# A change to a kernel

A Trainium2 kernel in Tile. Each change is traced through the code before it is run; then its result is given, and at the end why.

## The inputs

From the reference program:

~~~python
D_MODEL = 1024
BATCH = 1
SEQ = 256
DEPTH = 2
D_FF = 2816
N_EVEN = (DEPTH + 1) // 2
N_ODD = DEPTH // 2
N_ADA = 9
EPS = 1e-6
NEG_INF = -1e30
Q_BLOCK = 128
CONV_WIDTH = 512
CONV_GROUPS = 8
CONV_TAPS = 3
MLA_HEADS = 8
MLA_NOPE = 64
MLA_ROPE = 32
MLA_V = 64
Q_LORA = 256
KV_LORA = 128
ROPE_THETA = 10000.0
HY_IN = 3 * CONV_WIDTH + Q_LORA + KV_LORA + MLA_ROPE
HY_MIX = CONV_WIDTH + MLA_HEADS * MLA_V
NSA_HEADS = 16
NSA_KV_HEADS = 2
NSA_GROUP = NSA_HEADS // NSA_KV_HEADS
NSA_DK = 64
CMP_BLOCK = 32
CMP_STRIDE = 16
CMP_HID = 128
SLC_BLOCK = 64
N_SEL = 8
WINDOW = 512
FORCE_SCORE = 1e4
NSA_KV_W = 2 * NSA_KV_HEADS * NSA_DK
NSA_IN = NSA_HEADS * NSA_DK + 3 * NSA_KV_W + 3 * NSA_HEADS
HEAD_DIM = 64
MEM_DIM = D_MODEL // 4
MEM_HEADS = MEM_DIM // HEAD_DIM
MEM_LEN = 256
FOX_DIM = D_MODEL - MEM_DIM
FOX_HEADS = FOX_DIM // HEAD_DIM
CONV_DIM = D_MODEL - MEM_DIM
CONV_WIDTH_2 = 31
D_FF_2 = ((8 * D_MODEL // 3 + 127) // 128) * 128
N_EXPERTS = 8
TOP_K = 2
DEPTH_3 = 1
def setup_inputs(seed=0):
    out = dict(first_inputs(seed))
    for name, value in second_inputs(seed + 1).items():
        if name != "x":
            out[name + "_2"] = value
    for name, value in third_inputs(seed + 2).items():
        if name != "x":
            out[name + "_3"] = value
    return out
def setup_inputs(seed=0):
    import zlib
    import numpy as np
    out = dict(_drawn_inputs(seed))
    spreads = {}
    factors = {'hy_q_norm': 7.921,
     'hy_kv_norm': 8.0,
     'nsa_cmp_pe': 3.291,
     'nsa_gate_b': 6.179,
     'norm_mix_2': 4.004,
     'norm_mem_2': 8.0,
     'g_mq_2': 8.0,
     'g_mk_2': 8.0,
     'fox_g_q_2': 5.473,
     'fox_g_k_2': 4.301,
     'conv_b_in_2': 5.188,
     'conv_ln_g_2': 2.843,
     'conv_ln_b_2': 3.45,
     'q_norm_g_3': 5.06,
     'k_norm_g_3': 4.608,
     'norm_xattn_g_3': 6.756,
     'norm_mem_g_3': 4.302,
     'xq_norm_g_3': 7.039,
     'xk_norm_g_3': 6.845,
     'conv_b_3': 36.603,
     'norm_ffn_g_3': 3.67}
    for name, (base, spread) in spreads.items():
        noise = np.random.default_rng([zlib.crc32(name.encode()), seed]).standard_normal(out[name].shape)
        drawn = base * np.exp(spread * noise) if base else spread * noise
        out[name] = __import__('jax').numpy.asarray(drawn.astype(out[name].dtype))
    for name, factor in factors.items():
        out[name] = (out[name] * factor).astype(out[name].dtype)
    return out
~~~

## The kernel

This version passes the check below. Parts that the changes do not touch are left out, as marked.

~~~python
import math
from contextlib import ExitStack
import numpy as np
import concourse.bass as bass
import concourse.tile as tile
from concourse import mybir
from concourse.bass import ds
from concourse.masks import make_identity
F32 = mybir.dt.float32
F32R = mybir.dt.float32r
BF = mybir.dt.bfloat16
I32 = mybir.dt.int32
AF = mybir.ActivationFunctionType
OP = mybir.AluOpType
AX = mybir.AxisListType
PSUM = bass.MemoryType.PSUM
P = 128
D = 1024
KD = D // P
S = 256
FF = 2816
EPS = 1e-6
# ... lines 23 to 26 left out
class Packed:
    def __init__(self, nc, shapes):
# ... lines 29 to 32 left out
        for key, (shape, dtype) in shapes.items():
            n = int(np.prod(shape))
            self.aps[key] = nc.dram_tensor(f"w_{key}", (n,), mybir.dt.from_np(np.dtype(dtype)),
# ... lines 36 to 49 left out
        for key, (shape, dtype) in self.shapes.items():
# ... lines 51 to 64 left out
    first, cols = [], []
# ... lines 66 to 82 left out
        cols.append((n, 8, lambda a, n=n: chunked(a[n + "_3"][0])))
# ... lines 84 to 133 left out
class Norm:
    def __init__(self, bd, x, a, b, dst, inplace=False):
        self.bd, self.x, self.a, self.b, self.dst = bd, x, a, b, dst
        self.ss = [None, None]
        self.xn = list(x) if inplace else [None, None]
        self.inplace = inplace
    def ready(self):
        if callable(self.a):
            self.a, self.b = self.a()
    def stats(self, t, n):
# ... lines 144 to 148 left out
        sl = slice(n * 512, (n + 1) * 512)
# ... lines 150 to 155 left out
        nc.vector.tensor_scalar(v, v, EPS, None, op0=OP.add)
        return bd.rsqrt(bd.small(1, tag="r"), v, 1)
    def scale(self, t, act=False):
        bd, nc = self.bd, self.bd.nc
        r = self.factor(t)
        for n in range(2):
            sl = slice(n * 512, (n + 1) * 512)
# ... lines 163 to 166 left out
    def turn(self, t, halves=(0, 1)):
        bd, nc = self.bd, self.bd.nc
        a, b = self.a, self.b
        sl = slice(t * P, (t + 1) * P)
        hs = []
        for i in halves:
# ... lines 173 to 176 left out
            hv = bd.tmp().rearrange("p (c q) -> p c q", q=P)
# ... lines 178 to 180 left out
            else:
                for c in range(4):
# ... lines 183 to 186 left out
                    else:
                        nc.scalar.activation(hv[:, c], p[:, c * P:(c + 1) * P], AF.Identity, scale=a[:, k:k + 1],
                                             bias=b[:, k:k + 1])
            hs.append((c0, hv))
        for c0, hv in hs:
            bd.store_split((self.dst[0][:, c0:c0 + 4, sl], self.dst[1][:, c0:c0 + 4, sl]), hv)
    def all(self, t, act=False):
        for n in range(2):
            self.stats(t, n)
        self.scale(t, act)
class Twice(Norm):
    def ready(self):
        super().ready()
        self.g = self.bd.final_gains()
    def stats(self, t, n):
# ... lines 202 to 205 left out
        sl = slice(n * 512, (n + 1) * 512)
        x, y, ss = self.x[t][:, sl], self.xn[t][:, sl], self.ss[t]
        nc.vector.tensor_tensor(y, x, self.g[:, sl], op=OP.mult)
        nc.scalar.activation(bd.tmp(), x, AF.Square, accum_out=ss[:, n:n + 1])
        nc.scalar.activation(bd.tmp(), y, AF.Square, accum_out=ss[:, 2 + n:3 + n])
    def scale(self, t, act=False):
        bd, nc = self.bd, self.bd.nc
        v, ss = bd.small(2, tag="lnv"), self.ss[t]
# ... lines 214 to 218 left out
        for i, dst in enumerate((self.x[t], self.xn[t])):
            for n in range(2):
                sl = slice(n * 512, (n + 1) * 512)
                nc.vector.tensor_scalar(dst[:, sl], self.xn[t][:, sl], r[:, i:i + 1], None, op0=OP.mult)
class Router(Norm):
# ... lines 224 to 227 left out
    def scale(self, t, act=False):
        nc, g = self.bd.nc, self.g
        r = self.factor(t)
        for n in range(2):
            sl = slice(n * 512, (n + 1) * 512)
            nc.vector.scalar_tensor_tensor(self.xn[t][:, sl], self.x[t][:, sl], r, g[:, sl], op0=OP.mult, op1=OP.mult)
    def turn(self, t):
        bd, nc = self.bd, self.bd.nc
        zt = []
        for c in range(0, KD, 4):
            p = bd.transposes(self.xn[t][:, c * P:], 4)
            z = bd.tmp().rearrange("p (c q) -> p c q", q=P)
            (nc.scalar.copy if c else nc.vector.tensor_copy)(z, p)
            zt += [z[:, k] for k in range(4)]
        lp = bd.ps()
        for k, z in enumerate(zt):
            bd.mm(lp[:, :8], z, self.wr[:, k], k == 0, k == KD - 1)
# ... lines 245 to 254 left out
class Build:
    RAW, PART, SPLIT = 6, 1024, 4
    ON_DVE = (31, 31, 31, 4, 0, 0)
    def __init__(self, tc, pk, consts, out, stop=None, start=None, plan=None):
        self.tc, self.nc, self.pk, self.consts, self.result = tc, tc.nc, pk, consts, out
        self.stop, self.start = stop, start
        self.nid = 0
        self.plan, self.record = plan, []
        self.asked = self.loaded = self.cut = self.freed = 0
# ... lines 264 to 270 stand in the diff
        self.cp = ctx.enter_context(tc.tile_pool(name="cp", bufs=1))
        self.wp = ctx.enter_context(tc.tile_pool(name="wp", bufs=self.SPLIT))
        self.tp = ctx.enter_context(tc.tile_pool(name="tp", bufs=4))
        self.sp = ctx.enter_context(tc.tile_pool(name="sp", bufs=2))
        self.hp = ctx.enter_context(tc.tile_pool(name="hp", bufs=1))
        self.pp = ctx.enter_context(tc.tile_pool(name="pp", bufs=8, space=PSUM))
    def name(self, s):
        self.nid += 1
        return f"{s}_{self.nid}"
    def const(self, shape, dt, n):
        return self.cp.tile(shape, dt, tag=n, name=n)
    def tmp(self, cols=512, dt=F32, tag="tmp", bufs=None):
        kw = {} if bufs is None else {"bufs": bufs}
        return self.tp.tile([P, cols], dt, tag=tag, name=self.name(tag), **kw)
    def small(self, cols=32, dt=F32, tag="sm", bufs=2):
        return self.sp.tile([P, cols], dt, tag=tag + str(cols), name=self.name(tag), bufs=bufs)
    def ps(self):
        return self.pp.tile([P, 512], F32, tag="ps", name=self.name("ps"))
    def tile(self, pool, shape, tag, bufs=1, dt=F32):
        return pool.tile(shape, dt, tag=tag, name=self.name(tag), bufs=bufs)
    def setup(self):
        nc = self.nc
        self.x = self.const([P, 2, D], F32, "x")
# ... lines 294 to 303 left out
    def load_x(self):
        for t in range(2):
            self.nc.sync.dma_start(self.x[:, t], self.pk.flat("x", t * P * D, [[D, P], [1, D]]))
    def load(self, n, pool):
        a = self.consts[n]
        t = pool.tile(list(a.shape), F32, tag="tmp" if pool is self.tp else n, name=self.name(n))
        self.nc.gpsimd.dma_start(t, a)
        return t
    def load_row(self, key, off, n, pool, rows=P):
# ... lines 313 to 315 left out
    def load_cols(self, i, pool):
        width = sum(w for _, w, _ in COLS[i])
# ... lines 318 to 320 left out
        for n, w, _ in COLS[i]:
            self.off[n] = (o, w)
            o += w
    def col(self, n, i=None, w=1):
        o, width = self.off[n]
        return self.pcol[:, o:o + width] if i is None else self.pcol[:, o + i:o + i + w]
    def defer(self, f, wait=0):
        self.pending.append((f, wait))
    def run_pending(self, last=False):
        fs, self.pending = self.pending, []
        for f, wait in fs:
            if wait and not last:
                self.pending.append((f, wait - 1))
            else:
                f()
    def feed(self, n=1):
        for _ in range(min(n, len(self.fill))):
# ... lines 338 to 340 left out
            self.feed()
    def background(self, n=1):
        for _ in range(min(n, len(self.bg))):
            self.bg.pop(0)()
    def parts(self, n):
        return [(o, min(o + self.PART, n)) for o in range(0, n, self.PART)]
    def fetch(self, item, c0, c1):
        key, gather, n, _ = item
        t = self.wp.tile([P, self.PART], F32, tag="raw", name=self.name("raw"), bufs=self.RAW)
# ... lines 350 to 356 stand in the diff
            lim = self.freed + self.SPLIT - (0 if want is not None else spare)
            raw = self.raws.get(self.cut)
            if cut and raw and len(raw) == len(self.parts(self.plan[self.cut][2])) and self.cut < lim and \
                    (want is None or self.cut <= want):
# ... lines 361 to 367 stand in the diff
                if len(raw) == len(ps):
                    self.loaded += 1
            else:
                return
    def wtile(self, key, idx, k0, k1, cols):
        w = sum(c1 - c0 for c0, c1 in cols)
        n = (k1 - k0) * w
        assert n <= 2048
        if self.late:
            self.free(0, spare=0)
        i = self.asked
        self.asked += 1
        if self.plan is None:
            item = (key, wpiece(idx, k0, k1, cols), n, w)
            self.record.append(item)
            return self.split([self.fetch(item, *c) for c in self.parts(n)], n, w)
        assert self.plan[i][0] == key and self.plan[i][2:] == (n, w)
        self.pump(i)
        assert self.cut > i, (key, self.cut, i, self.freed)
        return self.ready.pop(i)
    def free(self, n=1, quiet=False, spare=1):
        n, self.late = n + self.late, 0
        self.freed += n
        self.pump(spare=spare)
        self.owed += n * self.rate
        if not quiet:
            n = min(int(self.owed), n + 1)
            self.owed -= n
            self.background(n)
    def split(self, parts, n, w, pool=None):
        nc = self.nc
        pool = pool or self.wp
        h = pool.tile([P, 2048], F32R, tag="wh", name=self.name("wh"))
        l = pool.tile([P, 2048], F32R, tag="wl", name=self.name("wl"))
        o = 0
        for t in parts:
            c = slice(o, o + t.shape[1])
# ... lines 405 to 410 stand in the diff
    def token_gemm(self, ps, xs, w, first, last):
        wh, wl = w
        for k, (a, b) in enumerate(xs):
            self.mm(ps, a, wh[:, k], first and k == 0, False)
            self.mm(ps, a, wl[:, k], False, False)
            self.mm(ps, b, wh[:, k], False, last and k == len(xs) - 1)
    def chunks(self, xs, k0=0, k1=None):
        k1 = xs[0].shape[1] if k1 is None else k1
        return [(xs[0][:, k], xs[1][:, k]) for k in range(k0, k1)]
    def of(self, xs, t, k0, k1):
        return [tuple(v[:, t * P:(t + 1) * P] for v in c) for c in xs[k0:k1]]
    def gemm(self, xs, groups, skew=False, half=None):
        kc = len(xs)
        outs, tiles = [], []
        for key, idx, cols in groups:
            w = sum(c1 - c0 for c0, c1 in cols)
            step = min(kc, 2048 // w)
            ps = [self.ps()[:, :w] for _ in range(2)]
            outs.append(ps)
            for k0 in range(0, kc, step):
                tiles.append((ps, key, idx, k0, min(kc, k0 + step), cols))
        if skew:
            ws = [self.wtile(key, idx, k0, k1, cols) for _, key, idx, k0, k1, cols in tiles]
        for t in range(2 if skew else 1):
            for i, (ps, key, idx, k0, k1, cols) in enumerate(tiles):
                if skew and i == len(tiles) - 1:
                    self.run_pending()
                w = ws[i] if skew else self.wtile(key, idx, k0, k1, cols)
                for u in ([t] if skew else range(2)):
                    self.token_gemm(ps[u], self.of(xs, u, k0, k1), w, k0 == 0, k1 == kc)
# ... lines 441 to 443 left out
                elif not skew or t == 1:
# ... lines 445 to 452 left out
        tiles = [(k0, k0 + 4, self.wtile(key, idx, k0, k0 + 4, cols)) for k0 in range(0, kc, 4)]
# ... lines 454 to 465 left out
    def out_steps(self, xs, key, idx, norm=None, gate=None, held=3):
        kc = len(xs)
        tiles = [(k, min(k + 2, kc)) for k in range(0, kc, 2)]
        held = min(held, len(tiles))
# ... lines 470 to 472 left out
        if gate is not None:
            gate = gate()
# ... lines 475 to 485 left out
        for i, (k0, k1) in enumerate(tiles[:-held]):
# ... lines 487 to 493 left out
            if i == 2 and gate is not None:
                row, gate = gate(), None
        ws = []
        for n in range(2):
# ... lines 498 to 503 left out
            if n == 0:
                self.run_pending()
                self.pump(spare=0)
                if gate is not None:
                    row, gate = gate(), None
# ... lines 509 to 527 left out
        for _ in self.out_steps(*args):
            pass
    def rsqrt(self, out, v, n):
# ... lines 531 to 535 left out
        a = self.small(32, F32, "rqa")[:, :n]
        if n == 1:
            h = self.small(n, F32, "rqh")
# ... lines 539 to 550 left out
    def rstd(self, x, n, junk):
        nc = self.nc
        ss = self.small(1, tag="ss")
        nc.scalar.activation(junk, x, AF.Square, accum_out=ss)
        v = self.small(1, tag="v")
        nc.vector.tensor_scalar(v, ss, 1.0 / n, EPS, op0=OP.mult, op1=OP.add)
        return self.rsqrt(self.small(1, tag="r"), v, 1)
    def store_split(self, hl, src):
        h, l = hl
        self.nc.scalar.copy(h, src)
        self.nc.vector.tensor_tensor(l, src, h.bitcast(F32), op=OP.subtract)
    def pair(self, pool, shape, tag, bufs=1):
        return tuple(pool.tile(shape, F32R, tag=tag + x, name=self.name(tag + x), bufs=bufs) for x in "hl")
    def norm(self, a, b=None):
        self.hT = self.pair(self.hp, [P, KD, S], "hT")
        return Norm(self, [self.x[:, t] for t in range(2)], a, b, self.hT)
    def ada_setup(self):
        nc = self.nc
        self.cact = self.tile(self.fp, [P, D], "cact")
# ... lines 570 to 586 stand in the diff
            self.aux_next += 1
    def ada(self, l, m):
        nc = self.nc
        while len(self.aux) < 2 and self.aux_next < self.aux_last:
            self.ada_load()
        t = self.aux.pop(0)
        c = self.mod[l][:, m:m + 1]
# ... lines 594 to 600 stand in the diff
        while self.ada_done < 72 * l + 8 * j + 8:
            self.background()
        return self.mod[l][:, 8 * j:8 * j + 8]
    def ada_norm(self, l, i):
        def gains():
            sh, sc = self.need(l, 3 * i), self.need(l, 3 * i + 1)
            a = self.small(8, tag="mg")
            self.nc.vector.scalar_tensor_tensor(a, sc, 1.0, self.col(f"norm_g{l}{i}"), op0=OP.add, op1=OP.mult)
            return a, sh
        return self.norm(gains)
    def ada_gate(self, l, i, factor):
        nc = self.nc
        g = self.need(l, 3 * i + 2)
        r = self.tile(self.fp, [P, D], "row")
        rv = r.rearrange("p (c q) -> p c q", q=P)
        for n in range(2):
            c = slice(4 * n, 4 * n + 4)
            nc.vector.tensor_tensor(rv[:, c], self.ident[:, None, :].to_broadcast([P, 4, P]),
                                    g[:, c, None].to_broadcast([P, 4, P]), op=OP.mult)
        def spread():
            for n in range(2):
                p = self.ps()
                sl = slice(n * 512, (n + 1) * 512)
                self.mm(p, self.ones, r[:, sl], True, True)
                nc.scalar.activation(r[:, sl], p, AF.Copy, scale=factor)
            return r
        return spread
    def add_rows(self, t, n, ps, gate=None):
        nc = self.nc
        x = self.x[:, t, n * 512:(n + 1) * 512]
        if gate is not None:
            y = self.tmp()
# ... lines 633 to 642 stand in the diff
                nc.scalar.activation(sa[:, :n], pa, AF.Silu)
# ... lines 644 to 650 stand in the diff
                    finish(t, pa[t], pb[t], 512, 4 * j)
            if ka == kb:
                pc, = self.gemm(xs, [(ka, ia, [(a0 + 2560, a0 + FF), (b0 + 2560, b0 + FF)])])
                pa, pb = [p[:, :256] for p in pc], [p[:, 256:] for p in pc]
            else:
                pa, pb = self.gemm(xs, [(k, i, [(o + 2560, o + FF)]) for k, i, o in ((ka, ia, a0), (kb, ib, b0))])
            for t in range(2):
                finish(t, pa[t], pb[t], 256, 20)
            self.out_gemm(self.chunks(gs), kd, idn, norm, gate)
    def transposes(self, src, n, w=P, rows=P):
        p = self.ps()
        for c in range(n):
            self.nc.tensor.transpose(p[:w, c * rows:(c + 1) * rows], src[:, c * w:(c + 1) * w],
                                     self.ident[:rows, :rows])
        return p[:w, :n * rows].rearrange("p (c q) -> p c q", q=rows)
    def turn_split(self, src, n, t, xs, c0):
        sl = slice(t * P, (t + 1) * P)
        for c in range(0, n, 4):
            m = min(4, n - c)
            p = self.transposes(src[:, c * P:], m)
            self.store_split(tuple(v[:, c0 + c:c0 + c + m, sl] for v in xs), p)
# ... lines 672 to 676 left out
    def attend_steps(self, pool, jobs):
# ... lines 678 to 688 left out
        def scores(u):
            nk, causal = u["nk"], u["job"]["causal"]
            s = u["s"] = self.ps()
            m, scale, bank = len(u["sub"]), u["job"]["scale"], u["bank"]
# ... lines 693 to 696 left out
            for i in range(0, m, w):
                q, k, _ = u["sub"][i]
# ... lines 699 to 713 left out
            for i in range(m):
                nc.scalar.activation(e[:, i * nk:(i + 1) * nk], s[:, i * nk:(i + 1) * nk], AF.Exp, bias=mx[:, i:i + 1],
                                     scale=scale, accum_out=bank["sums"][:, u["g"] + i:u["g"] + i + 1])
        def turn(u, i):
            n = len(u["sub"]) * u["nk"] // P
            p = self.transposes(u["e"], n)
            et = self.tile(pool, [P, 512], "et", 3)
            u["et"] = et[:, :n * P].rearrange("p (c q) -> p c q", q=P)
            if i % 2:
                nc.scalar.copy(u["et"], p)
            else:
                nc.vector.tensor_copy(u["et"], p)
        def values(u):
            bank, dv, nb = u["bank"], u["job"]["dv"], u["nk"] // P
            if bank["o"] is None:
                bank["o"] = self.ps()
            for i, (_, _, v) in enumerate(u["sub"]):
                c = (u["g"] + i) * dv
                for b in range(nb):
                    self.mm(bank["o"][:, c:c + dv], u["et"][:, i * nb + b], v(b), b == 0, b == nb - 1)
            if u["end"]:
                n, sums, h0 = bank["n"], bank["sums"], bank["h0"]
                r = self.small(n, tag="rec")
                if u["job"].get("guard"):
                    nc.vector.tensor_scalar(sums, sums, 1e-20, None, op0=OP.max)
                nc.vector.reciprocal(r, sums)
                u["job"]["out"](h0, h0 + n, bank["o"][:, :n * dv].rearrange("p (h d) -> p h d", d=dv), r)
# ... lines 741 to 756 left out
        for _, f in late:
# ... lines 758 to 764 left out
    def attend_out(self, pool, jobs, xs, key, idx, norm=None, gate=None):
        self.out = self.out_steps(xs, key, idx, norm, gate, 4)
        self.attend(pool, jobs)
        for _ in self.out:
# ... lines 769 to 791 left out
        return self.rsqrt(self.small(m, tag="hr"), v, m)
# ... lines 793 to 838 left out
    def memory_rows(self, key):
        ms = [self.tmp(D, F32, "xn", 2) for _ in range(2)]
# ... lines 841 to 851 left out
        xs = self.chunks(hT)
        for g, cols in groups:
# ... lines 854 to 865 left out
    def memory_2(self, n):
        nc = self.nc
        for i in range(2):
            k = self.kept[i][:, :512]
            v = self.kept[i][:, 512:]
            def finish(_, ps, i=i, k=k, v=v):
                kt, vt = self.tmp(), self.tmp()
                for t in range(2):
                    nc.scalar.copy(vt[:, t * S:(t + 1) * S], ps[t][:, S:])
                nc.gpsimd.dma_start(v, vt)
                ys = self.head_norm([p[:, :S] for p in ps], 4)
                def turn():
                    for t in range(2):
                        self.head_T(ys[t], 4, self.col(f"g_mk{i}"), kt.rearrange("p (j q) -> p j q", j=2), t)
                    nc.gpsimd.dma_start(k, kt)
                self.defer(turn, 1)
# ... lines 882 to 886 left out
    def memory_3(self, n):
        nc = self.nc
        def finish(g, ps):
            for t, y in enumerate(self.cross_norm(ps)):
                def turn(t=t, y=y):
                    k = self.tmp()
                    self.cross_T(y, "xk_norm_g", k.rearrange("p (c q) -> p c q", c=4), 0, 0)
                    d = self.kept3[:, g * D:(g + 1) * D].rearrange("p (c q) -> p c q", c=4)
                    nc.gpsimd.dma_start(d[:, :, t * P:(t + 1) * P], k.rearrange("p (c q) -> p c q", c=4))
                self.defer(turn, 1)
# ... lines 897 to 903 left out
    def memory_3_values(self):
        nc = self.nc
        hT = self.pair(self.hp, [P, KD, S], "hT")
# ... lines 907 to 909 left out
        def finish(g, ps):
            for t in range(2):
                v = self.tmp()
                (nc.scalar.copy if t else nc.vector.tensor_copy)(v, ps[t])
                o = 2 * D + t * D + g * 512
                nc.gpsimd.dma_start(self.kept3[:, o:o + 512], v)
# ... lines 916 to 918 left out
    def memories(self, *which):
        for i in which:
            if i == 2:
                steps = self.memory_3_values()
            else:
# ... lines 924 to 927 left out
                steps = f(n)
# ... lines 929 to 945 left out
    def cross_norm(self, xs):
# ... lines 947 to 949 left out
        for k, x in enumerate(xs):
            y = self.tmp()
            for h in range(2):
                o, i, s = y[:, h * 256:(h + 1) * 256], x[:, h * 256:(h + 1) * 256], r[:, 2 * k + h:2 * k + h + 1]
                if h:
                    nc.scalar.activation(o, i, AF.Copy, scale=s)
# ... lines 956 to 959 left out
    def cross_T(self, y, g, dst, c0, t):
        p = self.transposes(y, 4)
        d = dst[:, c0:c0 + 4, t * P:(t + 1) * P]
        if t:
            for c in range(4):
                self.nc.scalar.activation(d[:, c], p[:, c], AF.Copy, scale=self.col(g, c % 2))
        else:
            self.nc.vector.tensor_tensor(d.rearrange("p (h c) q -> p h c q", c=2), p.rearrange("p (h c) q -> p h c q", c=2),
                                         self.col(g, 0, 2)[:, None, :, None].to_broadcast([P, 2, 2, P]), op=OP.mult)
    def memory_kv(self, i, pool):
        st = self.tile(pool, [P, 2, 2, S], "mkv")
        self.nc.gpsimd.dma_start(st.rearrange("p j t q -> p (j t q)"), self.kept[i])
        return st[:, 0], st[:, 1]
    def memory_job(self, t, mq, mk, mv, o, done=None):
        row = lambda h: slice((h // 2) * 64, (h // 2) * 64 + 64)
        heads = [(mq[row(h), h % 2, t * P:(t + 1) * P], mk[row(h), h % 2], lambda b, h=h: mv[:, b, h * 64:(h + 1) * 64])
                 for h in range(4)]
        return {"t": t, "heads": heads, "scale": 0.125, "causal": False, "dv": 64, "out": self.scaled_out(o, 64),
                "done": done}
# ... lines 979 to 985 stand in the diff
        xs = self.chunks(self.hT)
        with ExitStack() as ctx:
            outer = ctx.enter_context(tc.tile_pool(name=self.name("hy"), bufs=1))
            conv = self.pair(outer, [P, 4, S], "conv")
            qT = self.tile(outer, [96, 8, S], "qT")
            kT = self.tile(outer, [96, 8, S], "kT")
            v = self.tile(outer, [P, 2, 8, 64], "v")
            with tc.tile_pool(name=self.name("hyi"), bufs=1) as pool:
# ... lines 994 to 996 left out
                ms = self.small(4, tag="ms")
                cn = [self.tmp() for _ in range(2)]
                parts = (slice(0, 256), slice(256, 384))
                for t in range(2):
                    for j, c in enumerate(parts):
                        nc.scalar.activation(cn[t][:, c], low[t][:, c], AF.Square, accum_out=ms[:, 2 * j + t:2 * j + t + 1])
                for j, n in enumerate((256, 128)):
                    nc.vector.tensor_scalar(ms[:, 2 * j:2 * j + 2], ms[:, 2 * j:2 * j + 2], 1 / n, EPS, op0=OP.mult, op1=OP.add)
                r = self.rsqrt(self.small(4, tag="msr"), ms, 4)
                for t in range(2):
                    for j, c in enumerate(parts):
                        rt = r[:, 2 * j + t:2 * j + t + 1]
                        if j:
                            nc.scalar.activation(cn[t][:, c], low[t][:, c], AF.Copy, scale=rt)
                        else:
                            nc.vector.tensor_scalar(cn[t][:, c], low[t][:, c], rt, None, op0=OP.mult)
                    nc.scalar.copy(cn[t][:, 384:416], low[t][:, 384:416])
# ... lines 1014 to 1016 left out
                def turn():
                    for t in range(2):
                        p = self.transposes(cn[t], 3)
                        h = self.tmp()
                        for c in range(3):
                            g = self.col("hy_q_norm", c) if c < 2 else self.col("hy_kv_norm", 0)
                            nc.scalar.activation(h[:, c * P:(c + 1) * P], p[:, c], AF.Copy, scale=g)
                        sl = slice(t * P, (t + 1) * P)
                        self.store_split((cs[0][:, :, sl], cs[1][:, :, sl]),
                                         h[:, :384].rearrange("p (c q) -> p c q", q=P))
# ... lines 1027 to 1065 left out
            with tc.tile_pool(name=self.name("hya"), bufs=1) as pool:
# ... lines 1067 to 1075 left out
    def nsa(self, norm):
        tc, nc = self.tc, self.nc
        xs = self.chunks(self.hT)
        with ExitStack() as ctx:
            outer = ctx.enter_context(tc.tile_pool(name=self.name("ns"), bufs=1))
# ... lines 1081 to 1093 left out
            with tc.tile_pool(name=self.name("nsi"), bufs=1) as pool:
# ... lines 1095 to 1099 left out
                def keys(j, t, src):
                    y = (self.tmp() if j else self.tile(pool, [P, 512], "ks", 2))[:, :S].rearrange("p (g i d) -> p g i d", g=2, i=2)
                    nc.vector.tensor_copy(y, src.rearrange("p (g d) -> p g d", g=2)[:, :, None, :].to_broadcast([P, 2, 2, 64]))
                    def turn():
                        p = self.transposes(y.rearrange("p g i d -> p (g i d)"), 2)
                        nc.vector.tensor_copy(kT[:64, j, :, 0, t * P:(t + 1) * P], p[:64])
                        nc.scalar.copy(kT[64:, j, :, 1, t * P:(t + 1) * P], p[64:])
# ... lines 1107 to 1134 left out
                steps = self.compress(cw, blk, w2, kc, vc, own)
# ... lines 1136 to 1150 left out
            with tc.tile_pool(name=self.name("nsa"), bufs=1) as pool:
# ... lines 1152 to 1155 left out
                    o = self.fp.tile([P, D], F32, tag="aux", name=self.name("o"), bufs=3)
# ... lines 1157 to 1183 left out
        last, self.aux_last = self.aux_last, 0
        while self.aux:
            self.background()
        self.aux_last = last
        return [self.compress_weight(b) for b in range(3)]
    def compress_weight(self, b):
        w = self.fp.tile([P, D], F32, tag="aux", name=self.name("cw"), bufs=3)
# ... lines 1191 to 1203 left out
        nc.scalar.activation(e, hid, AF.Exp, scale=-1.0)
# ... lines 1205 to 1234 left out
        nc.scalar.activation(e, e, AF.Exp, scale=0.125)
# ... lines 1236 to 1252 left out
    def fox(self, norm):
        tc, nc = self.tc, self.nc
        xs = self.chunks(self.hT)
        with ExitStack() as ctx:
            outer = ctx.enter_context(tc.tile_pool(name=self.name("fx"), bufs=1))
# ... lines 1258 to 1262 left out
            with tc.tile_pool(name=self.name("fxi"), bufs=1) as pool:
# ... lines 1264 to 1297 left out
                def turn(y, dst, g, t):
                    f = y.rearrange("p h d -> p (h d)")
                    for h in range(0, 12, 4):
                        tr = self.transposes(f[:, h * 66:], 4, 66)
                        d = dst[:, h:h + 4, t * P:(t + 1) * P]
                        if h == 4:
                            nc.vector.tensor_scalar(d, tr, g, None, op0=OP.mult)
                        else:
                            nc.scalar.activation(d, tr, AF.Copy, scale=g)
# ... lines 1307 to 1349 left out
    def conformer(self, norm):
        tc, nc = self.tc, self.nc
        xs = self.chunks(self.hT)
        with ExitStack() as ctx:
            outer = ctx.enter_context(tc.tile_pool(name=self.name("cf"), bufs=1))
# ... lines 1355 to 1410 left out
                def turn():
                    b = [self.ps() for _ in range(2)]
                    for t in range(2):
                        for i in range(4):
                            o = (i // 2) * S + t * P
                            nc.tensor.transpose(b[i % 2][:, o:o + P], ys[t][:, i * P:(i + 1) * P], self.ident)
                    for c in range(2):
                        glu(4 + c, b[c][:, :S], b[c][:, S:])
                    for t in range(2):
                        self.head_T(ms[t], 4, self.col("g_mq1"), mq, t)
                    self.refill(self.attend_steps(pool, jobs), 10)
# ... lines 1422 to 1491 left out
        gate, pos = (self.tile(outer, [P, 2, 8], n) for n in ("gat", "pos"))
        most = self.tile(outer, [P, 1], "most", dt=I32)
        lg, rank, mask = rt.lg, rt.rank, rt.mask
        with tc.tile_pool(name=self.name("rt"), bufs=1) as pool:
# ... lines 1496 to 1526 left out
    def gather(self, pool, zs, slot, pos, mask, gate, n, bufs=2):
# ... lines 1528 to 1532 left out
        of = oh.bitcast(F32)
# ... lines 1534 to 1557 left out
        steps = [hot] + [lambda k=k: chunk(k) for k in range(KD)] + [back]
        return (xt, sg, ot), steps
    def experts(self, pool, todo, hooks=None):
# ... lines 1561 to 1563 left out
        def up(e, j):
            xs, _, _, weights = todo[e]
# ... lines 1566 to 1579 left out
            def turn():
                self.store_split(hs, self.transposes(g, 4))
            self.defer(turn)
        def down(e, j):
# ... lines 1584 to 1593 left out
            if j == 6:
                _, sg, ot, _ = todo[e]
# ... lines 1596 to 1615 left out
    def moe(self):
        tc, nc = self.tc, self.nc
        with ExitStack() as ctx:
            outer = ctx.enter_context(tc.tile_pool(name=self.name("moe"), bufs=1))
            slot = self.load("slot", outer)
            zs, mask, gate, pos, most = self.route(outer)
            with tc.tile_pool(name=self.name("moi"), bufs=1) as pool:
                todo, hooks = [], {}
                def prepare(e0):
                    es = (e0, e0 + 1)
                    (xt, sg, ot), steps = self.gather(pool, zs, slot, *([a[:, :, e] for e in es] for a in (pos, mask, gate)), 2)
                    for i, e in enumerate(es):
# ... lines 1628 to 1632 left out
                        sl = slice(i * P, (i + 1) * P)
# ... lines 1634 to 1636 left out
                steps = prepare(0)
# ... lines 1638 to 1642 left out
                for e0 in (2, 4, 6):
                    def first(e0=e0):
                        steps = prepare(e0)
# ... lines 1646 to 1667 left out
                        t = self.tile(pool, [P, c1 - c0], "raw", 2)
# ... lines 1669 to 1690 left out
                ys.append(self.tile(pool, [P, 512], "py", 2))
# ... lines 1692 to 1704 left out
    def third_mix(self, norm):
        tc, nc = self.tc, self.nc
        xs = self.chunks(self.hT)
        with ExitStack() as ctx:
            outer = ctx.enter_context(tc.tile_pool(name=self.name("tm"), bufs=1))
# ... lines 1710 to 1713 left out
            with tc.tile_pool(name=self.name("tmi"), bufs=1) as pool:
# ... lines 1715 to 1725 left out
                def half(t, ps):
                    r = self.head_rstd(ps, 8, 64)
                    for i, dst in enumerate((qT, kT)):
# ... lines 1729 to 1739 left out
                        def turn(z=z, dst=dst):
                            nc.scalar.copy(dst[:, :, t * P:(t + 1) * P], self.transposes(z.rearrange("p h d -> p (h d)"), 4))
# ... lines 1742 to 1744 left out
                steps = self.pooling(pu, mix, pool, means)
# ... lines 1746 to 1751 left out
            with tc.tile_pool(name=self.name("tma"), bufs=1) as pool:
# ... lines 1753 to 1761 left out
    def cross(self, norm):
        tc, nc = self.tc, self.nc
        xs = self.chunks(self.hT)
        with ExitStack() as ctx:
            outer = ctx.enter_context(tc.tile_pool(name=self.name("xa"), bufs=1))
# ... lines 1767 to 1771 left out
            def half(t, ps):
                for i, y in enumerate(self.cross_norm(ps)):
                    def turn(i=i, y=y):
                        self.cross_T(y, "xq_norm_g", qT, 4 * i, t)
# ... lines 1776 to 1781 left out
            with tc.tile_pool(name=self.name("xaa"), bufs=1) as pool:
# ... lines 1783 to 1792 left out
    def conv_ffn(self):
        tc, nc = self.tc, self.nc
        xs = self.chunks(self.hT)
        with tc.tile_pool(name=self.name("cff"), bufs=1) as pool:
            gs = self.pair(pool, [P, FF // P, S], "gT")
            cols = lambda j: [(o + j * 256, o + j * 256 + 256) for o in (0, FF)]
            def finish(j, ps):
                ys = {}
                for c in range(2):
                    for half in range(2):
                        f, p = 22 * half + 2 * j + c, ps[half][:, c * S:(c + 1) * S]
                        y = ys[c, half] = self.tile(pool, [P, S], "cy", 4)
                        nc.scalar.activation(y, p, AF.Identity, scale=self.col("conv_w3", 88 + f), bias=self.col("conv_b3", f))
                        for k in (1, 0):
                            n = 2 - k
                            nc.vector.scalar_tensor_tensor(y[:, n:], p[:, :S - n], self.col("conv_w3", 44 * k + f), y[:, n:],
                                                           op0=OP.mult, op1=OP.add)
                for c in range(2):
                    a, b = ys[c, 0], ys[c, 1]
                    nc.scalar.activation(a, a, AF.Silu)
                    nc.vector.tensor_tensor(a, a, b, op=OP.mult)
                    self.store_split((gs[0][:, 2 * j + c], gs[1][:, 2 * j + c]), a)
            for j, p in enumerate(self.gemm(xs, [("w_up_3", 0, cols(j)) for j in range(2)], True)):
# ... lines 1816 to 1818 left out
                def turn(j=j, ys=ys):
                    ps = [self.ps() for _ in range(2)]
                    for t in range(2):
                        for i in range(4):
                            o = (i % 2) * S + t * P
                            nc.tensor.transpose(ps[i // 2][:, o:o + P], ys[t][:, i * P:(i + 1) * P], self.ident)
                    finish(j, ps)
                self.defer(turn, j)
            for j in range(2, FF // 256):
                ps = [self.ps() for _ in range(2)]
                outs = [ps[half][:, c * S:(c + 1) * S] for half in range(2) for c in range(2)]
                self.channel_gemm(xs, "w_up_3", 0, cols(j), outs)
                finish(j, ps)
            self.out_gemm(self.chunks(gs), "w_down_3", 0)
    def final_gains(self):
        self.need(1, 8)
        g = self.fp.tile([P, D], F32, tag="aux", name="final_g", bufs=3)
        self.nc.gpsimd.dma_start(g, self.pk.flat("final_g", 0, [[0, P], [1, D]]))
        return g
    def second_norm(self):
        if not self.block:
            return self.norm(self.col("norm_mix0"))
        self.hT = self.pair(self.hp, [P, KD, S], "hT")
        def gains():
            a = self.small(8, tag="mg")
            self.nc.vector.tensor_copy(a, self.col("norm_mix0"))
            return a, None
        return Twice(self, [self.x[:, t] for t in range(2)], gains, None, self.hT)
    def whole_norm(self, n):
        n.ready()
        n.all(0)
        for half in range(2):
            n.stats(1, half)
        n.turn(0)
# ... lines 1853 to 1874 stand in the diff
                sl = slice(n * 512, (n + 1) * 512)
                self.nc.sync.dma_start(self.result[t * P:(t + 1) * P, sl], self.x[:, t, sl])
    def run(self):
        nc, tc = self.nc, self.tc
        norms = {"x01": lambda: self.ada_norm(0, 0), "x02": lambda: self.ada_norm(0, 1), "x03": lambda: self.ada_norm(0, 2),
                 "x11": lambda: self.ada_norm(1, 0), "x12": lambda: self.ada_norm(1, 1), "x13": lambda: self.ada_norm(1, 2),
                 "y01": self.second_norm, "y02": lambda: self.norm(self.col("norm_ffn0")),
                 "y11": lambda: self.norm(self.col("norm_mix1")), "y12": self.router,
                 "z1": lambda: self.norm(self.col("norm_mix_g")),
                 "z2": lambda: self.norm(self.col("norm_xattn_g")), "z3": lambda: self.norm(self.col("norm_ffn_g"))}
        first = [("x01", lambda n: self.first_ffn(0, 0, n)), ("x02", self.hybrid), ("x03", lambda n: self.first_ffn(0, 2, n)),
# ... lines 1886 to 1888 left out
        order = [n for n, _ in first + others]
        alone = {"z1", self.start} - {None, "x01"}
        self.done, self.block = False, self.start in order[:6] or self.start is None
        def go(steps):
            for n, f in steps:
                if self.start is not None and n != self.start:
# ... lines 1895 to 1903 left out
        none = lambda: None
        with ExitStack() as ctx:
            self.pools(ctx)
            ctx.enter_context(tc.manual_schedule())
            self.dp = ctx.enter_context(tc.tile_pool(name="dp", bufs=1, space=bass.MemoryType.DRAM))
            self.kept = [self.dp.tile([P, D], F32, tag=f"m{i}", name=f"kept{i}") for i in range(2)]
            self.kept_h = [self.dp.tile([P, KD * S], F32, tag=f"h{i}", name=f"kept_h{i}") for i in range(2)]
            self.kept3 = self.dp.tile([P, 4 * D], F32, tag="m3", name="kept3")
# ... lines 1912 to 1920 stand in the diff
                if self.start in order[5:]:
                    self.memories(0)
                go(first)
            with tc.tile_pool(name="op", bufs=1) as pool:
                self.load_cols(1, pool)
                if self.start in order[7:]:
                    self.memories(1)
                if self.start in order[9:]:
                    self.memories(2)
                go(others[:2])
                with tc.tile_pool(name="rp", bufs=1) as self.rp:
                    go(others[2:4])
                go(others[4:])
                self.run_pending()
                self.dump()
_INS = ['x', 'c', 'positions', 'ada_w', 'ada_b', 'norm_g', 'final_g', 'ff_w13', 'ff_w2', 'hy_w_in', 'hy_conv_w',
# ... lines 1937 to 1944 left out
def trace(nc, inputs, plan, stop=None, dbg=None):
# ... lines 1946 to 1948 left out
    for i in range(2):
        consts[f"pcol{i}"] = np.concatenate([f(inputs) for _, _, f in COLS[i]], 1)
    aps = {n: nc.dram_tensor(f"k_{n}", a.shape, mybir.dt.from_np(a.dtype), kind="ExternalInput").ap()
           for n, a in consts.items()}
    out = nc.dram_tensor("out", (S, D), F32, kind="ExternalOutput").ap()
    with tile.TileContext(nc) as tc:
        b = Build(tc, pk, aps, out, stop, dbg, plan)
# ... lines 1956 to 1961 left out
def build(nc, inputs, stop=None, dbg=None):
    import concourse.bacc as bacc
    plan = trace(bacc.Bacc("TRN2", target_bir_lowering=False, num_devices=1), inputs, None, stop, dbg)
# ... lines 1965 to 1973 left out
~~~

## The check

Each version is built for the chip and then run in the instruction-level simulator with its race detector on. The run must end, and the outputs must be finite and agree with the reference within bounds. A version can fail by a data race, a semaphore race, a deadlock, NaN or inf, wrong values, a read of memory that it has not written, or a refusal by the build. The simulator fills memory that was never written with NaN and refuses most reads of bytes that still belong to an earlier tile. Tile gives a tile its slot at its first write; tiles of one tag take their slots in the order in which the code first writes them, while other ready work may be reordered; a deadlock over slots is found when the kernel is built.

## Change 1, to the kernel above

~~~diff
--- before.py
+++ after.py
@@ -264,7 +264,7 @@
         self.raws, self.ready = {}, {}
         self.bg, self.pending, self.fill = [], [], []
         self.owed = self.rate = self.late = 0
-        self.out = self.early = None
+        self.out = self.early = self.between = None
         self.on_pool = False
     def pools(self, ctx):
         tc = self.tc
@@ -350,7 +350,7 @@
         src = self.pk.take(key, P, c1 - c0, lambda a: gather(a).reshape(P, n)[:, c0:c1])
         self.nc.sync.dma_start(t[:, :c1 - c0], src)
         return t[:, :c1 - c0]
-    def pump(self, want=None, spare=1, cut=True):
+    def pump(self, want=None, spare=1, cut=True, room=RAW):
         if self.plan is None:
             return
         while True:
@@ -361,7 +361,7 @@
                 del self.raws[self.cut]
                 self.ready[self.cut] = self.split(raw, *self.plan[self.cut][2:4])
                 self.cut += 1
-            elif self.loaded < len(self.plan) and sum(map(len, self.raws.values())) < self.RAW:
+            elif self.loaded < len(self.plan) and sum(map(len, self.raws.values())) < room:
                 item, raw = self.plan[self.loaded], self.raws.setdefault(self.loaded, [])
                 ps = self.parts(item[2])
                 raw.append(self.fetch(item, *ps[len(raw)]))
@@ -405,6 +405,9 @@
             nc.scalar.copy(h[:, c], t)
             (nc.gpsimd if self.on_pool else nc.vector).tensor_tensor(l[:, c], t, h[:, c].bitcast(F32), op=OP.subtract)
             o = c.stop
+            if self.between is not None:
+                f, self.between = self.between, None
+                f()
         return (h[:, :n].rearrange("p (k w) -> p k w", w=w), l[:, :n].rearrange("p (k w) -> p k w", w=w))
     def mm(self, out, lhsT, rhs, start, stop):
         self.nc.tensor.matmul(out, lhsT, rhs, start=start, stop=stop)
@@ -570,17 +573,16 @@
         nc.sync.dma_start(self.cact, self.pk.flat("c", 0, [[0, P], [1, D]]))
         nc.scalar.activation(self.cact, self.cact, AF.Silu)
         self.mod = [self.tile(self.fp, [P, 72], f"mod{l}") for l in range(2)]
-        self.bg = [lambda l=l, m=m: self.ada(l, m) for l in range(2) for j in (0, 1, 2, 3, 4, 5, 6, 7, 8)
-                   for m in range(8 * j, 8 * j + 8)]
+        self.ada_order = [(0, m) for c in range(8) for m in (8 + c, c)] + [(i // 72, i % 72) for i in range(16, 144)]
+        self.bg = [lambda l=l, m=m: self.ada(l, m) for l, m in self.ada_order]
         self.ada_done = 0
         self.aux = []
         self.aux_next, self.aux_last = 0, 144
     def ada_load(self):
         i = self.aux_next
-        if i < self.aux_last and (len(self.aux) < 3 or i < 16 and self.early is not None):
-            l, m = divmod(i, 72)
-            pool, bufs = (self.early, 12) if self.early is not None and i < 16 else (self.fp, 3)
-            t = pool.tile([P, D], F32, tag="aux", name=self.name("aux"), bufs=bufs)
+        if i < self.aux_last and (len(self.aux) < 3 or i < 16 and self.early):
+            l, m = self.ada_order[i]
+            t = self.early[i % 8] if self.early and i < 16 else self.fp.tile([P, D], F32, tag="aux", name=self.name("aux"), bufs=3)
             a = self.pk.take("ada_w", P, D, lambda a: np.ascontiguousarray(a[l][:, m * P:(m + 1) * P].T))
             self.nc.sync.dma_start(t, a)
             self.aux.append(t)
@@ -594,7 +596,7 @@
         nc.vector.scalar_tensor_tensor(t, t, 1.0, self.cact, op0=OP.mult, op1=OP.mult, accum_out=c)
         self.ada_done += 1
         self.ada_load()
-        if m % 8 == 7:
+        if m % 8 == 7 and (l or m > 15):
             s = slice(m - 7, m + 1)
             nc.vector.tensor_tensor(self.mod[l][:, s], self.mod[l][:, s], self.col(f"ada_b{l}", m - 7, 8), op=OP.add)
     def need(self, l, j):
@@ -633,10 +635,13 @@
             nc.vector.tensor_tensor(y, ps, gate[:, n * 512:(n + 1) * 512], op=OP.mult)
             ps = y
         nc.vector.tensor_tensor(x, ps, x, op=OP.add)
-    def ffn(self, ka, ia, a0, kb, ib, b0, kd, idn, norm=None, gate=None):
+    def ffn(self, ka, ia, a0, kb, ib, b0, kd, idn, norm=None, gate=None, lead=False):
         nc, tc = self.nc, self.tc
-        xs = self.chunks(self.hT)
         with tc.tile_pool(name=self.name("ffn"), bufs=1) as pool:
+            if lead:
+                steps = self.lead(pool, ka, ia, [(o + 512 * j, o + 512 * j + 512) for j in range(2) for o in (a0, b0)])
+                ps = next(steps)
+            xs = self.chunks(self.hT)
             gs = self.pair(pool, [P, FF // P, S], "gT")
             def finish(t, pa, pb, n, c0):
                 sa = self.tmp()
@@ -644,7 +649,12 @@
                 g = self.tmp()
                 nc.vector.tensor_tensor(g[:, :n], sa[:, :n], pb, op=OP.mult)
                 self.defer(lambda: self.turn_split(g, n // P, t, gs, c0))
-            for j in range(5):
+            for t in range(2 if lead else 0):
+                self.run_pending()
+                for j in range(2):
+                    finish(t, ps[2 * j], ps[2 * j + 1], 512, 4 * j)
+                ps = next(steps, None)
+            for j in range(2 if lead else 0, 5):
                 groups = [(k, i, [(o + 512 * j, o + 512 * j + 512)]) for k, i, o in ((ka, ia, a0), (kb, ib, b0))]
                 pa, pb = self.gemm(xs, groups, j == 0)
                 for t in range(2):
@@ -979,7 +989,8 @@
     def first_ffn(self, l, i, norm):
         f = 0 if i == 0 else 1
         self.rate = {(0, 0): 1.65, (0, 2): 1.25, (1, 0): 1.25, (1, 2): 0.5}[l, i]
-        self.ffn("ff_w13", (l, f), 0, "ff_w13", (l, f), FF, "ff_w2", (l, f), norm, lambda: self.ada_gate(l, i, 0.5))
+        self.ffn("ff_w13", (l, f), 0, "ff_w13", (l, f), FF, "ff_w2", (l, f), norm, lambda: self.ada_gate(l, i, 0.5),
+                 l == i == 0)
         self.rate = 0
     def hybrid(self, norm):
         tc, nc = self.tc, self.nc
@@ -1853,22 +1864,68 @@
         n.scale(1)
         self.pump()
         self.defer(lambda: n.turn(1))
-    def begin(self):
-        n = self.ada_norm(0, 0)
-        with self.tc.tile_pool(name="early", bufs=1) as self.early:
+    def lead(self, pool, key, idx, cols):
+        nc = self.nc
+        self.norm(None)
+        xs = self.chunks(self.hT)
+        with ExitStack():
+            space = [self.tile(pool, [P, FF // P * S], f"gT{i}") for i in "hl"]
+            self.early = [v[:, i:i + D] for v, n in zip(space, (3, 5)) for i in range(0, n * D, D)]
+            xT = space[0][:, 3 * D:].rearrange("p (k s) -> p k s", s=S)[:, :KD]
+            self.load_x()
             self.ada_setup()
-            for i in range(12):
+            for i in range(8):
                 self.ada_load()
-                if i == 2:
-                    self.load_x()
+                if i % 2:
+                    self.pump(cut=False, room=min(i + 1, self.RAW))
+            a, b, one = (self.small(8, tag=n) for n in ("mg", "mg", "lm"))
+            nc.gpsimd.tensor_scalar(one, self.col("ada_b0", 8, 8), 1.0, None, op0=OP.add)
+            def gains(c):
+                self.background(2)
+                i = slice(c, c + 1)
+                nc.vector.tensor_scalar(a[:, i], self.mod[0][:, 8 + c:9 + c], one[:, i], self.col("norm_g00", c), op0=OP.add, op1=OP.mult)
+                nc.vector.tensor_scalar(b[:, i], self.mod[0][:, i], self.col("ada_b0", c), None, op0=OP.add)
+            xn = [self.tmp(D, F32, "xn", 2) for _ in range(2)]
+            ss, v = self.small(4, tag="ms"), self.small(2, tag="lnv")
             for t in range(2):
-                self.background(6)
-                n.all(t, True)
-            self.pump(cut=False)
-            n.ready()
-        n.turn(0)
-        self.pump()
-        n.turn(1)
+                for n in range(2):
+                    sl = slice(n * 512, (n + 1) * 512)
+                    nc.scalar.activation(xn[t][:, sl], self.x[:, t, sl], AF.Square, accum_out=ss[:, 2 * t + n:2 * t + n + 1])
+            nc.vector.tensor_tensor(v, ss[:, 0::2], ss[:, 1::2], op=OP.add)
+            nc.vector.tensor_scalar(v, v, 1.0 / D, EPS, op0=OP.mult, op1=OP.add)
+            r = self.rsqrt(self.small(2, tag="lnr"), v, 2)
+            for n in range(2):
+                sl = slice(n * 512, (n + 1) * 512)
+                nc.scalar.activation(xn[0][:, sl], self.x[:, 0, sl], AF.Copy, scale=r[:, :1])
+                nc.vector.tensor_scalar(xn[1][:, sl], self.x[:, 1, sl], r[:, 1:], None, op0=OP.mult)
+            gains(0)
+            for n in range(2):
+                for t in range(2):
+                    p = self.transposes(xn[t][:, n * 512:], 4)
+                    (nc.vector.tensor_copy if t else nc.scalar.copy)(xT[:, 4 * n:4 * n + 4, t * P:(t + 1) * P], p)
+            ps = [[self.ps() for _ in cols] for _ in range(2)]
+            for c in range(KD):
+                if c:
+                    gains(c)
+                def between():
+                    hv, i = self.tmp()[:, :S], slice(c, c + 1)
+                    nc.scalar.activation(hv, xT[:, c], AF.Identity, scale=a[:, i], bias=b[:, i])
+                    self.store_split(xs[c], hv)
+                if c < KD - 1:
+                    self.between = between
+                else:
+                    between()
+                w = self.wtile(key, idx, c, c + 1, cols)
+                for t in range(2):
+                    for g, p in enumerate(ps[t]):
+                        self.token_gemm(p, self.of(xs, t, c, c + 1), tuple(v[:, :, g * 512:(g + 1) * 512] for v in w),
+                                        c == 0, c == KD - 1)
+                    if c == KD - 1:
+                        if t == 0:
+                            self.early = None
+                        yield ps[t]
+                self.freed += 1
+                self.pump(cut=c > KD - 3)
     def dump(self):
         for t in range(2):
             for n in range(2):
@@ -1912,9 +1969,7 @@
             self.setup()
             with tc.tile_pool(name="fp", bufs=1) as self.fp:
                 self.load_cols(0, self.fp)
-                if self.start in (None, "x01"):
-                    self.begin()
-                else:
+                if self.start not in (None, "x01"):
                     self.load_x()
                     if self.start in order[1:6]:
                         self.ada_setup()
~~~

### Trace

1. The hunks in order.
- `between` starts as None.
- `pump` gains `room=RAW`.
- `split` calls `between` once, after a part.
- `ada_order` interleaves the first 16 items, and `ada_load` puts them in `self.early[i % 8]`.
- `ada` skips the bias add for l=0, m≤15.
- `ffn` gains `lead`, with finishes for j=0,1 and the loop then starting at 2. `first_ffn` passes `l == i == 0`.
- `begin` becomes `lead`: tags gTh/gTl, xn, mg8, lm8, ms4, lnv2, lnr2, and eight ps banks.
- The main body no longer calls `begin` and keeps the other start cases.

2. `room=RAW` sits in the class body after `RAW, PART, SPLIT = 6, 1024, 4`, so the name resolves. The first loop calls `pump` at i=1,3,5,7 with room 2,4,6,6, which never exceeds the six raw slots.

3. Can `between` fail to fire, leaving xs[c] unwritten? It fires only in `split`.
- On the recording pass `wtile` always calls `split`.
- With a plan, it needs cut == c when `wtile` is reached. Before c=0 every pump has `cut=False`, so cut=0. `pump(0)` meets `self.cut <= want` and lim=0+4, cuts item 0 (2048 columns, two parts), and `between` runs after part one.
- The end of c=0 calls `self.pump(cut=c > KD - 3)`, that is `c > 5`, so False. The same holds through c=5, so items 1 to 6 are cut inside their own `wtile`.
- The end of c=6 has cut=True, freed=7, lim=7+4-1=10, and may cut 7, 8 and 9. At c=7 the code takes `else: between()` directly, before the matmuls.

Each chunk is written once, before its use. `late` starts at 0, and even a cut from `free(0, spare=0)` would come after `self.between` is set.

4. Weight slots. wh/wl have four each. At the end of c=6 the live items are 6,7,8,9, and item 9 takes item 5's slot, whose matmuls are already written in code. `freed` reaches 8 after the second yield. No allocation waits on a reader that stands later in the code.

5. Early slices. space tiles are 22*256 = 5632 columns.
- From the first: columns 0, 1024, 2048 as three slices, then 5632-3072=2560 columns viewed as k=10 and cut to 8 for xT.
- From the second: five slices to 5120.

That gives eight disjoint slices plus xT. Items 0..7 load first. ada 0 reads slice 0 and only then calls `ada_load`, which writes item 8 to `early[0]`; that write-after-read hazard is inside one tile, and Tile tracks accesses. ada 7 loads item 15. ada 8 to 12 load nothing, since aux holds at least three and i=16. At ada 13 aux drops to two and item 16 goes to `self.fp`. `gains` runs eight times two, so all 16 early items are consumed, in FIFO order matching `ada_order`.

6. Could gs overwrite space while it is read? Tags gTh/gTl have one slot, and gs is asked for after the first `next(steps)`. Its first write is in the deferred `turn_split`, run by `self.run_pending()` at t=1. The last xT read is `between()` at c=7 and the last early read is ada 15 in `gains(7)`, both before the first yield. The slot passes on after those, and gs writes its own elements before reading them in `out_gemm`. The sizes match, at 22528 bytes a partition.

7. PSUM. Four transpose tiles are evacuated, then `ps` takes 2*4=8, all of the pool. Does anything inside the c loop ask for a ninth? `gains` runs `ada` (a DVE operation with an accumulator output), `between` uses tmp, and `split` uses ACT and DVE; none does. After yield t=0, `finish` reads ps[0] with ACT and DVE. The deferred transposes request a bank only at t=1, after those readers stand in code, so a bank is free by then. Each accumulator has its own bank, starts with `c == 0` and runs to c=7. The Trainium skill's PSUM page makes `first_mm` clear one bank's bits only, so the open groups do not harm each other.

8. Layout. cols order is j0a, j0b, j1a, j1b, w=2048, and `n = (k1 - k0) * w` is 2048, which meets the assertion. `ps[2*j], ps[2*j+1]` pairs a with b, and `4*j` gives chunks 0..3 and 4..7. The loop from j=2 continues at chunk 8. The gather in `wpiece` is left out; it is called with a list of column ranges as elsewhere.

9. Modulation. Scale is m=8..15, shift m=0..7, as `need(l, 3*i+1)` and `need(l, 3*i)` had it.
- `one` = ada_b[8+c]+1; a = (mod+one)*norm_g; b = mod + ada_b. The skipped bias is thus supplied.
- The remaining order is `(i // 72, i % 72)` for 16..143, so `need(0,2)` waits for 24 done, which covers m 16..23, and m=23 adds its bias.
- mod columns 0..15 of l=0 have no other reader in the printed order.

10. Statistics. ss column is 2t+n, so `0::2` plus `1::2` sums halves per t. `rsqrt` with n=2 has its general body left out, but other calls use 4 and m. r[:, :1] and r[:, 1:] are [P,1] scalars. xn is fully rewritten before the transposes. `one` runs on GpSimd from SBUF to SBUF, which is legal. DVE's two pointer scalars are both F32, meeting the same-dtype rule of the Trainium skill's VectorE page.

11. tmp has four slots. At t=0, sa and g twice make four; the g tiles are read at t=1's `run_pending`, before the new finishes. The two left pending at t=1 enter `gemm` for j=2 as two g tiles; where a non-skew gemm runs pending lies in left-out lines.

12. Names and sources. `self.norm(None)` sets hT before `chunks`, and in `ffn` xs is formed after the first `next`, from the same hT. `norm` in `go` is left out. `load_cols(0)` precedes, so ada_b0 and norm_g00 are present. x is loaded at the head of `lead`. On the sync queue an aux load waits for an earlier DVE read, so likely no cycle forms. The early pool of twelve 4 KiB tiles is gone, and lm8 adds a few bytes.

13. No fault follows from the printed lines. The riskiest access is the matmul read of xs[c], written through `between`; `cut=c > KD - 3` with the direct call at c=7 closes it. Next is the reuse of gTh/gTl, closed by the reads preceding the first yield. The remaining doubt lies in left-out lines of `go`, `gemm` and `rsqrt`. The forecast is a pass.

Verdict before the run: it passes the check (chance of passing: 86 in 100).

### Result

The version passed the check.

## Why change 1 passed

A near version deadlocked:

~~~text
DeadlockException: Deadlock detected!
Tile gTh_88_554 (needed by I-581, InstTensorCopy from kernel.py::563) is waiting for a slot of tag 'gTh' of pool 'ffn_2' (bufs=1); all of that tag's slots are held by gTh_5_107.
Tile raw_103_608 (needed by I-609, InstDMACopy from kernel.py::351) is waiting for a slot of tag 'raw' of pool 'wp' (bufs=6); all of that tag's slots are held by raw_80_522, raw_81_524, raw_82_526, raw_83_528, raw_84_530, raw_85_532.
If the tiles on a line above must be live at the same time, raise bufs= for their tag or give some of them another tag.
  line 2023, in kernel: arrays = build(nc, inputs)
  line 2017, in build: return trace(nc, inputs, plan, stop, dbg)
[cut]
~~~

From that version to this one:

~~~diff
--- before.py
+++ after.py
@@ -1912,5 +1912,8 @@
                     nc.scalar.activation(hv, xT[:, c], AF.Identity, scale=a[:, i], bias=b[:, i])
                     self.store_split(xs[c], hv)
-                self.between = between
+                if c < KD - 1:
+                    self.between = between
+                else:
+                    between()
                 w = self.wtile(key, idx, c, c + 1, cols)
                 for t in range(2):
~~~

The weak place is chunk 7 of `xs`, because `between` fires only when `split` runs. For c from 0 to 6 the next `wtile` must cut its own item, so the callback runs before the matmuls. At the end of c=6, `self.pump(cut=c > KD - 3)` is True: cut is 7, `freed` is 7, lim is 7+4-1=10, and six raws hold items 7, 8 and 9. All three are cut, so `wtile` for item 7 splits nothing. `if c < KD - 1: ... else: between()` therefore writes `xs[7]` directly.

The near version had only `self.between = between`. By the code, the callback then stayed set past the c=7 matmuls and past both yields. `ffn` ran `run_pending()`, whose `turn_split` first writes the new gTh, before the generator resumed and `pump` cut another item. Only then did `between` read `xT`, which lies in the old gTh.

The message fits: gTh_88_554 waits for a slot held by gTh_5_107. With bufs=1 the old tile cannot be freed before its last reader, and under `manual_schedule` each engine keeps the written order, in which that reader (`between`'s `nc.scalar.activation`) stands behind the new tile's first write (`nc.scalar.copy`) on the same engine. The full raw tag is likely the same stall, since its splits stand behind it. The deadlock came at the build; the unwritten `xs[7]` that those matmuls would also have read is not run.

On a chip. No chip run of this version is shown, and a pass in the simulator leaves that open.

The trace in hindsight. The forecast was right. Step 3 decided it: it found that the pump after c=6 "may cut 7, 8 and 9" and that c=7 takes the direct call. Step 6 gave the other half, that the last `xT` read precedes the first yield and so the first write of the new gTh. Recounted: room 2, 4, 6, 6; lim 10; eight early slices; 5632 columns or 22528 bytes; eight banks; 24 done for `need(0,2)`. Steps 8, 10, 11 and 12 rested partly on left-out lines (`wpiece`, `rsqrt`, `gemm`, `go`); the pass settles those doubts for this check.

To carry over. When a write is hung on a callback that fires only if a later call does work, check each trip, the last above all, for a prefetch that already did that work. Then see whether the late callback still reads a tile whose single slot the next tile of its tag takes first.
